# A transformer block with windowed attention and a squared-ReLU feed-forward

A Trainium2 kernel in Tile, and a series of changes to it. Each change is traced through the code, then its result is given.

The kernel normalises 1024 tokens, projects them, runs two kinds of windowed attention, adds the output projection to the residual, applies a squared-ReLU feed-forward and ends with a final norm. The projections and the feed-forward split each fp32 operand into a high and a low part, and `mm3` sums three matmuls of them in PSUM. Both feed-forward multiplications use seven block products per block: `order1` lists those of the first, `prepare1` makes their weight operands ahead of time, and `product1` runs them while `turn()` slips in operand work four times per product. SBUF tiles share rotating tags, mainly `pg` with 35 slots, `pg2` with 10 and `ws` with 3, and the PSUM chains of the first multiplication share three `ab` slots. Data dependencies and slot releases order the engines; tiles of one tag take their slots in the order in which the code first writes them.

## The inputs

The reference program's inputs, by name, type and shape:

~~~text
x: float32 [1, 1024, 1024]
norm1_g: float32 [1, 1024]
w_in: float32 [1, 1024, 2304]
sinks_a: float32 [1, 8]
rel_bias_b: float32 [1, 8, 257]
out_norm_a_g: float32 [1, 512]
out_norm_b_g: float32 [1, 512]
w_out: float32 [1, 1024, 1024]
norm2_g: float32 [1, 1024]
w_ff1: float32 [1, 1024, 4096]
w_ff2: float32 [1, 4096, 1024]
final_norm_g: float32 [1024]
~~~

## The kernel

This version passes the check below. Parts that the changes do not touch are left out, as marked.

~~~python
from contextlib import ExitStack
import concourse.bass as bass
import concourse.tile as tile
from concourse import mybir
from concourse._compat import with_exitstack
from concourse.masks import make_identity
F32 = mybir.dt.float32
F32R = mybir.dt.float32r
AF = mybir.ActivationFunctionType
ALU = mybir.AluOpType
PSUM = bass.MemoryType.PSUM
DRAM = bass.MemoryType.DRAM
P = 128
SEQ = 1024
D = 1024
NK = D // P
TB = SEQ // P
HALF = 512
DFF = 4096
NQ = DFF // (4 * P)
HD = 64
EPS = 1e-6
NEG = -1e30
BIG = 3e38
QA0, KA0, VA0, QB0, KB0, VB0 = 0, 512, 640, 768, 1280, 1792
NPAGES = 35
GQ = 2
AHEAD1 = 2
AT_ONCE = 3
AHEAD2 = 2
LOAD2 = 3
LOOK_AHEAD = 2
START_FILL = 3
A_FILL = 7
B_FILL = (11, 14)
LAST_FILL = ((12, 9), (12, 10))
NEXT_AT = {(4, 2): (1, 2), (6, 4): (1, 1, 2, 2), (10, 4): (1, 3, 4, 7)}
POOL_NORM = ((1, 0), (1, 1))
# ... lines 39 to 56 left out
):
    nc = tc.nc
    cp = ctx.enter_context(tc.tile_pool(name="cp", bufs=1))
    main = ctx.enter_context(tc.tile_pool(name="main", bufs=1))
    cv = ctx.enter_context(tc.tile_pool(name="cv", bufs=1))
    small = ctx.enter_context(tc.tile_pool(name="small", bufs=4))
    dp = ctx.enter_context(tc.tile_pool(name="dp", bufs=1, space=DRAM))
    def f(ap):
        return ap.bitcast(F32)
    def page(shape, name, dt=F32R):
        return main.tile(shape, dt, tag="pg", bufs=NPAGES, name=name)
    def stage(shape, name, dt=F32):
        return main.tile(shape, dt, tag="ws", bufs=3, name=name)
    ident = cp.tile([P, P], F32, name="ident")
    make_identity(nc, ident)
    ones = cv.tile([P, 1], F32, name="ones")
    nc.vector.memset(ones, 1.0)
    eps4 = cv.tile([P, 1], F32, name="eps4")
    nc.vector.memset(eps4, EPS / 4)
    nsink = cv.tile([P, 8], F32, name="nsink")
    psink = cv.tile([P, 8], F32, name="psink")
    ogc = cv.tile([P, 8], F32, name="ogc")
    g1c = cv.tile([P, 8], F32, name="g1c")
    nc.scalar.dma_start(g1c, norm1_g)
    warm = cv.tile([P, 1], F32, name="warm")
    nc.scalar.activation(warm, eps4, AF.Sqrt)
    small.tile([P, 120], F32, tag="pad", bufs=1, name="pad")
    last_load = [None]
    def load(dst, src, mark=False):
        ins = nc.sync.dma_start(dst, src)
        if last_load[0] is not None:
            dep = mybir.DependencyInfo(mybir.DependencyClass.NoSync, mybir.DependencyReason.DATA)
            tc.add_manual_dep(ins.ins, last_load[0], dep, reason="program order")
        if mark:
            last_load[0] = ins.ins.name
    pe_order = {"on": False, "last": None}
    def pe(ins):
        if pe_order["on"]:
            if pe_order["last"] is not None:
                dep = mybir.DependencyInfo(mybir.DependencyClass.NoSync, mybir.DependencyReason.DATA)
                tc.add_manual_dep(ins.ins, pe_order["last"], dep, reason="program order")
            pe_order["last"] = ins.ins.name
    def matmul(*args, **kw):
        pe(nc.tensor.matmul(*args, **kw))
    def transpose(*args):
        pe(nc.tensor.transpose(*args))
    def split_l(engine, lo, full, hi):
        engine.tensor_tensor(lo, full, f(hi), ALU.subtract)
    def rstd(ss, n, width, name, r=None):
        if r is None:
            r = small.tile([P, width], F32, tag=f"rs{width}", name=f"r_{name}")
        u = small.tile([P, width], F32, tag=f"ru{width}", bufs=2, name=f"u_{name}")
        w = small.tile([P, width], F32, tag=f"rw{width}", bufs=2, name=f"w_{name}")
        q = small.tile([P, width], F32, tag=f"rq{width}", bufs=2, name=f"q_{name}")
        nc.scalar.activation(u, ss, AF.Sqrt, bias=eps4, scale=1.0 / (4 * n))
        nc.vector.tensor_scalar(w, ss, 1.0 / (4 * n), EPS / 4, ALU.mult, ALU.add)
        nc.vector.reciprocal(q, u)
        if width == 1:
            nc.vector.tensor_scalar(w, w, q, u, ALU.mult, ALU.add)
        else:
            nc.vector.tensor_tensor(w, w, q, ALU.mult)
            nc.vector.tensor_tensor(w, w, u, ALU.add)
        nc.vector.reciprocal(r, w)
        return r
    def mm3(ps, a, b, start, stop, shared=False):
        matmul(ps, a[0], b[0], start=start, stop=False, skip_group_check=shared)
        matmul(ps, a[0], b[1], start=False, stop=False, skip_group_check=shared)
        matmul(ps, a[1], b[0], start=False, stop=stop, skip_group_check=shared)
    def load_weight(src, shape, name, low_engine, cuts=1, pieces=1):
        st = stage(shape, f"st_{name}")
        w = [page(shape, f"w{hl}_{name}") for hl in range(2)]
        def steps():
            n = shape[1] // cuts
            for i in range(0, shape[1], n):
                load(st[:, i : i + n], src[:, i : i + n])
                for j in range(i, i + n, n // pieces):
                    c = slice(j, j + n // pieces)
                    nc.scalar.activation(w[0][:, c], st[:, c], AF.Copy)
                    split_l(low_engine, w[1][:, c], st[:, c], w[0][:, c])
                yield
        if cuts > 1:
            return w, steps()
        for _ in steps():
            pass
        return w
    def dram(shape, name):
        return dp.tile(shape, F32, tag=name, name=name)
    yd = dram([8, P, 2, 2, HALF], "yd")
    hB = [dram([P, 2, D], f"hB{n}") for n in range(TB // 2)]
    ud = [[dram([P, 2, HALF], f"ud{n}_{p}") for p in range(1, 8)] for n in range(NQ)]
    ap_ = ExitStack()
    sp_ = ExitStack()
    sp = sp_.enter_context(tc.tile_pool(name="sp", bufs=1))
    sps = sp_.enter_context(tc.tile_pool(name="sps", bufs=1, space=PSUM))
    r1 = cv.tile([P, TB], F32, name="r1")
    R1 = page([P, SEQ], "R1", F32)
    xT_src = xT.rearrange("(k p) s -> p k s", p=P)
    nT = [[[page([P, 2, HALF], f"nT{t}{hl}{g}") for g in range(4)] for hl in range(2)] for t in range(2)]
    xs = {}
    def load_xT(t, k):
        if k % 2 == 0:
            xs[t] = sp.tile([P, 2, HALF], F32, tag="xs", bufs=6, name=f"xs{t}{k // 2}")
        src = xs[t][:, k % 2]
        nc.sync.dma_start(src, xT_src[:, k, t * HALF : (t + 1) * HALF])
        gain = g1c[:, k : k + 1]
        hi, lo = (nT[t][hl][k // 2][:, k % 2] for hl in range(2))
        nc.scalar.activation(hi, src, AF.Copy, scale=gain)
        nc.vector.scalar_tensor_tensor(lo, src, gain, f(hi), ALU.mult, ALU.subtract)
    def token_scales(t):
        ss = small.tile([P, 4], F32, tag="ss4", name=f"ss1_{t}")
        for b in range(4):
            tb = 4 * t + b
            xr = sp.tile([P, D], F32, tag="xr", bufs=4, name=f"xr{tb}")
            load(xr, x[tb * P : (tb + 1) * P, :], True)
            nc.scalar.activation(xr, xr, AF.Square, accum_out=ss[:, b : b + 1])
        rstd(ss, D, 4, f"n1_{t}", r1[:, 4 * t : 4 * t + 4])
    def scales_along(t):
        tp = sps.tile([P, HALF], F32, tag="r", bufs=2, name=f"r1_{t}")
        for b in range(4):
            transpose(tp[:, b * P : (b + 1) * P], r1[:, 4 * t + b : 4 * t + b + 1].to_broadcast([P, P]), ident)
        nc.scalar.activation(R1[:, t * HALF : (t + 1) * HALF], tp, AF.Copy)
    def project(acc, w, t, ks=range(NK)):
        for k in ks:
            n = [nT[t][hl][k // 2][:, k % 2, :] for hl in range(2)]
            mm3(acc, (w[0][:, k], w[1][:, k]), n, k == 0, k == NK - 1)
    def place(acc, kind, name, dst, t, low_engine):
        if name == "vA":
            st = page([P, 2, HALF], f"ts_{name}_{t}")
        else:
            st = main.tile([P, 2, HALF], F32R, tag="tst", bufs=2, name=f"ts_{name}_{t}")
        c = slice(t * HALF, (t + 1) * HALF)
        if kind == "v":
            nc.vector.tensor_tensor(f(st[:, 0]), acc, R1[:, c], ALU.mult)
            return lambda *where: turn_v(st, name, dst, t, *where)
        if kind[0] == "q":
            nc.vector.scalar_tensor_tensor(f(st[:, 1]), acc, HD**-0.5, R1[:, c], ALU.mult, ALU.mult)
# ... lines 193 to 204 left out
    def turn_v(st, name, dst, t, psum, tag, bufs):
        tp = psum.tile([P, 4, 2, HD], F32, tag=tag, bufs=bufs, name=f"vt_{name}_{t}")
        for b in range(4):
            transpose(tp[:, b].rearrange("p a c -> p (a c)"), f(st[:, 0, b * P : (b + 1) * P]), ident)
        hi = dst[t][:, :, :, :HD]
        nc.scalar.activation(hi, tp, AF.Copy)
        split_l(nc.vector, dst[t][:, :, :, HD:], tp, hi)
    def proj_weight(c0, name, low_engine, *cuts):
        return load_weight(w_in[:, c0 : c0 + P].rearrange("(k p) c -> p k c", p=P), [P, NK, P], name, low_engine, *cuts)
    def new_q(name):
        return [page([P, SEQ], f"Q{name}{s}") for s in range(2)]
    def new_k(name):
        return [page([P, SEQ], f"K{name}{s}") for s in range(4)]
    def new_v(name):
        return [page([P, 4, 2, 2 * HD], f"V{name}{t}") for t in range(2)]
    def in_proj(c0, kind, name, dst, new):
# ... lines 221 to 223 left out
        for t in range(2):
            acc = aps.tile([P, HALF], F32, tag="w", bufs=3, name=f"ip_{name}_{t}")
# ... lines 226 to 239 left out
    KA, VA, Q = new_k("A"), new_v("A"), new_q("A0")
    first = [("k", KA0, "kA", KA), ("q", QA0, "qA0", Q), ("v", VA0, "vA", VA)]
    def load_steps(plan):
        for work in plan:
            if isinstance(work, int):
                load_xT(0, work)
            else:
                next(work)
# ... lines 248 to 258 left out
    def first_acc(n, t):
        return sps.tile([P, HALF], F32, tag=f"ip{n}{t}", bufs=1, name=f"ip_{first[n][2]}_{t}")
    def first_place(n, t, acc):
        kind, _, name, dst = first[n]
        return place(acc, kind, name, dst, t, nc.vector)
# ... lines 264 to 284 left out
    aps = ap_.enter_context(tc.tile_pool(name="aps", bufs=1, space=PSUM, reuse_waits="tile"))
    at = ap_.enter_context(tc.tile_pool(name="at", bufs=1, reuse_waits="tile"))
    padF = [at.tile([P, 2, 2 * P], F32R, name=f"padF{i}") for i in range(1)]
    padL = [at.tile([P, 2, 2 * P], F32R, name=f"padL{i}") for i in range(2)]
# ... lines 289 to 293 left out
    def window(kind, i):
        nb = min(i, 1 if kind == "A" else 4) + 1
        return i - nb + 1, nb * P
# ... lines 297 to 309 left out
    def exponentials(kind, i, bias, init, S, pr, nm, sm):
        k0, n = window(kind, i)
        w = (2 if kind == "A" else 5) * P
        bs = bias[:, w - n : w]
        if n > 512:
            v = lambda a: a.rearrange("p (a b) -> p a b", a=2)
            nc.vector.tensor_tensor_reduce(v(pr[:, :n]), S[:, :, :320], v(bs), -1.0, init, ALU.add, ALU.min, nm)
        else:
            nc.vector.tensor_tensor_reduce(pr[:, :n], S[:, 0, :n], bs, -1.0, init, ALU.add, ALU.min, nm)
        nc.scalar.activation(pr[:, :n], pr[:, :n], AF.Exp, bias=nm, scale=-1.0, accum_out=sm)
        return k0, n, pr
    def stats(name):
        return [small.tile([P, 4], F32, tag=t, name=f"{t}_{name}") for t in ("nm", "sm", "rc")]
    def split_transposed(tp, T, lo, hi):
        nc.scalar.activation(T[:, 0, lo:hi], tp, AF.Copy)
        split_l(nc.vector, T[:, 1, lo:hi], tp, T[:, 0, lo:hi])
    sq = {}
    class Pair:
        def __init__(self, kind, j, Q, K, V, y=None):
            self.kind, self.j, self.Q, self.K, self.V, self.y = kind, j, Q, K, V, y
            self.m = j if kind == "A" else 4 + j
            self.bias, self.out = [], {}
        def biases(self):
            if self.bias:
                return self.bias
            for s in range(2):
                h = 2 * self.j + s
                b = at.tile([P, 5 * P], F32, tag="bias", bufs=2, name=f"b_{self.kind}{h}")
# ... lines 338 to 347 left out
        def rows(self, t):
            if t not in self.out:
                self.out[t] = (
                    at.tile([P, HALF], F32, tag="Y", bufs=2, name=f"Y{self.m}_{t}"),
                    at.tile([P, HALF], F32, tag="yc", bufs=1, name=f"yc{self.m}_{t}"),
                )
            return self.out[t]
# ... lines 355 to 375 left out
    class UnitA:
        def __init__(self, pair, i0):
            self.pair, self.i0, self.name = pair, i0, f"A{pair.j}_{i0}"
            self.first = [lambda s=s: self.score(s) for s in range(2)]
            self.second = [lambda: self.turn(0), lambda: self.turn(1), lambda: self.apply(0), lambda: self.apply(1)]
            self.P = {}
            self.T = {}
            self.banks = [[x for x in ((i0 - 1, (0,)), (i0 + 1, (1,))) if x[0] >= 0], [(i0, (0, 1))]]
        def score(self, s):
            p, j = self.pair, self.pair.j
            if s == 0:
                self.nm, self.sm, self.rc = stats(self.name)
                self.S = aps.tile([P, 2, 2, 2 * P], F32, tag="S", bufs=2, name=f"S_{self.name}")
            pt = at.tile([P, 5 * P], F32, tag="P", bufs=6, name=f"P_{self.name}_{s}")
# ... lines 390 to 409 left out
        def turn(self, u):
            tp = aps.tile([P, HALF], F32, tag="w", bufs=3, name=f"pt_{self.name}_{u}")
            T = self.T[u] = at.tile([P, 2, HALF], F32R, tag="PT", bufs=3, name=f"T_{self.name}_{u}")
            col = 0
            for kb, qs in self.banks[u]:
                for b in qs:
                    for s in range(2):
                        k0, _, q = self.P[b, s]
                        transpose(tp[:, col : col + P], q[:, (kb - k0) * P : (kb - k0 + 1) * P], ident)
                        col += P
            split_transposed(tp[:, :col], T, 0, col)
        def apply(self, u):
            p = self.pair
            if u == 0:
                self.av = aps.tile([P, 2, 2, P], F32, tag="av", bufs=1, name=f"av_{self.name}")
# ... lines 425 to 446 left out
    class UnitB:
        def __init__(self, pair, s, t):
            self.pair, self.s, self.t, self.h = pair, s, t, 2 * pair.j + s
            self.i0, self.name = 4 * t, f"B{self.h}_{t}"
            self.kbs = list(range(max(0, self.i0 - 4), self.i0 + 4))
            self.first = [lambda b=b: self.score(b) for b in range(4)]
            self.second = [lambda n=n: self.step(n) for n in range(len(self.kbs) + 2)]
            self.P = {}
            self.T = {}
        def score(self, b):
# ... lines 457 to 460 left out
            S = aps.tile([P, 2, 512], F32, tag="S", bufs=2, name=f"S_{self.name}_{b}")
            pt = at.tile([P, 5 * P], F32, tag="P", bufs=6, name=f"P_{self.name}_{b}")
# ... lines 463 to 468 left out
        def step(self, n):
            if n < len(self.kbs):
                self.turn(self.kbs[n])
            if n > 1:
                self.apply(self.kbs[n - 2])
        def span(self, kb):
            return range(max(kb, self.i0), min(kb + 4, self.i0 + 3) + 1)
        def turn(self, kb):
            qs = self.span(kb)
            w = len(qs) * P
            tp = aps.tile([P, HALF], F32, tag="w", bufs=3, name=f"pt_{self.name}_{kb}")
            for n, i in enumerate(qs):
                k0, _, q = self.P[i]
                transpose(tp[:, n * P : (n + 1) * P], q[:, (kb - k0) * P : (kb - k0 + 1) * P], ident)
            c0 = (qs[0] - self.i0) * P
            if w == P:
                front = c0 == 0
                pads = padF if front else padL
                T = pads[pad_count[front] % len(pads)]
                pad_count[front] += 1
                lo = 0 if front else P
                c0 -= lo
                split_transposed(tp[:, :w], T, lo, lo + P)
                w = 2 * P
            else:
                T = at.tile([P, 2, HALF], F32R, tag="PT", bufs=3, name=f"T_{self.name}_{kb}")
                split_transposed(tp[:, :w], T, 0, w)
            self.T[kb] = (T, c0, w)
        def apply(self, kb):
            p = self.pair
            first, last = kb == self.kbs[0], kb == self.kbs[-1]
            if first:
                self.av = aps.tile([P, HALF], F32, tag="av", bufs=1, name=f"av_{self.name}")
            T, c0, w = self.T[kb]
            for hl in range(2):
                matmul(
                    self.av[:, c0 : c0 + w], p.V[kb // 4][:, kb % 4, self.s], T[:, hl, :w],
                    start=first and hl == 0, stop=last and hl == 1, skip_group_check=True,
                )
            if not last:
# ... lines 509 to 513 left out
            if self.s:
                engine = nc.vector if p.m == 7 and self.t == 1 else nc.gpsimd
                engine.tensor_tensor(ym, ym, yc, ALU.add)
                p.finish(self.t)
    def split_y(y, src, m):
        gain = ogc[:, m : m + 1]
        nc.scalar.activation(y[:, 0], src, AF.Copy, scale=gain)
        nc.vector.scalar_tensor_tensor(y[:, 1], src, gain, f(y[:, 0]), ALU.mult, ALU.subtract)
    def new_y(m):
        return [page([P, 2, HALF], f"y{t}_{m}") for t in range(2)]
    def group_rstd(kind, psum, tag, bufs, r):
        ps = psum.tile([P, TB], F32, tag=tag, bufs=bufs, name=f"ss_{kind}")
        for tb in range(TB):
            matmul(ps[:, tb : tb + 1], sq[kind][:, tb * P : (tb + 1) * P], ones, start=True, stop=True)
        return rstd(ps, HALF, TB, f"g{kind}", r)
    nc.vector.tensor_scalar(nsink, psink, -1.0, None, ALU.mult)
    def load_y(m):
        y = new_y(m)
        for t in range(2):
            nc.sync.dma_start(f(y[t]), yd[m, :, t])
        return y
    def out_weight(m):
        return load_weight(w_out[m * P : (m + 1) * P, :], [P, D], f"o{m}", pool, 1, 2)
    hres = {}
    def out_proj_step(ps, ys, ws, q, tb, c):
        y = ys[q][tb // 4][:, :, tb % 4 * P : (tb % 4 + 1) * P]
        mm3(ps, (y[:, 0], y[:, 1]), [v[:, c] for v in ws[q]], q == 0, q == 3)
    class Filler:
        def __init__(self):
            self.queue = []
            self.due = 0.0
        def add(self, name, work, started=False):
            self.queue.append([name, work, started])
        def ready(self, n):
            for item in self.queue[:n]:
                if not item[2]:
                    next(item[1])
                    item[2] = True
        def step(self):
            while self.queue:
                self.ready(2)
                try:
                    next(self.queue[0][1])
                    return
                except StopIteration:
                    self.queue.pop(0)
        def steps(self, n):
            self.due += n
            while self.due >= 1:
                self.due -= 1
                self.step()
        def finish(self, name):
            while any(q[0] == name for q in self.queue):
                self.step()
    def interleave(unit, nexts, n_fill):
        rows = len(unit.second)
        at_row = NEXT_AT.get((rows, len(nexts)), [n * rows // len(nexts) for n in range(len(nexts))])
        done = 0
        for r, work in enumerate(unit.second):
            work()
            while done < len(nexts) and at_row[done] <= r:
                nexts[done]()
                done += 1
            fill.steps(n_fill / rows)
    def out_proj_a():
        ys, ws = [], []
# ... lines 580 to 583 left out
        for tb in range(TB):
            h = hres[tb] = page([P, D], f"h{tb}", F32)
            nc.sync.dma_start(h, x[tb * P : (tb + 1) * P, :])
            for dh in range(2):
                c = slice(dh * HALF, (dh + 1) * HALF)
                ps = aps.tile([P, HALF], F32, tag="w", bufs=3, name=f"op_A_{tb}_{dh}")
                for q in range(4):
                    out_proj_step(ps, ys, ws, q, tb, c)
                    if q == 3:
                        nc.vector.scalar_tensor_tensor(h[:, c], ps, rA[:, tb : tb + 1], h[:, c], ALU.mult, ALU.add)
                    yield
    fill = Filler()
    units = []
    fill.add("A1", ahead_A1, True)
    for j in range(4):
        if j > 1:
            fill.add(f"A{j}", in_proj(QA0 + j * P, "q", f"qA{j}", Qs[j], new_q))
        pair = Pair("A", j, Qs[j], KA, VA)
        units += [(UnitA(pair, i0), f"A{j}", A_FILL) for i0 in range(0, TB, 2)]
    y7 = new_y(7)
    for j in range(4):
        Q, K, V = [], [], []
        fill.add(f"B{j}", in_proj(KB0 + j * P, "k", f"kB{j}", K, new_k))
        fill.add(f"B{j}", in_proj(QB0 + j * P, "q", f"qB{j}", Q, new_q))
        fill.add(f"B{j}", in_proj(VB0 + j * P, "v", f"vB{j}", V, new_v))
        pair = Pair("B", j, Q, K, V, y7 if j == 3 else None)
        units += [(UnitB(pair, s, t), f"B{j}", B_FILL[t] if j < 3 else LAST_FILL[t][s]) for t in range(2) for s in range(2)]
    fill.add("out", out_proj_a())
    ahead = []
    def look_ahead(n):
        while len(ahead) < n and todo:
            unit, name, _ = todo.pop(0)
            fill.finish(name)
            ahead.append(unit)
            yield from unit.first
    todo = list(units)
    ys, ws = [], []
    for n, piece in enumerate(look_ahead(LOOK_AHEAD)):
        piece()
        fill.steps(START_FILL)
        if n == 1:
            turn_last(aps, "w", 3)
# ... lines 626 to 635 left out
    rB = small.tile([P, TB], F32, tag="rB", bufs=1, name="rB")
# ... lines 637 to 641 left out
    mp = mp_.enter_context(tc.tile_pool(name="mp", bufs=1, reuse_waits="tile"))
    mps = mp_.enter_context(tc.tile_pool(name="mps", bufs=1, space=PSUM, reuse_waits="tile"))
    def flat(t):
        return t.rearrange("p a b -> p (a b)")
    def page2(shape, name, dt=F32):
        return mp.tile(shape, dt, tag="pg2", bufs=10, name=name)
    def tst(shape, name):
        return main.tile(shape, F32, tag="tst", bufs=2, name=name)
    def pair_psum(name):
        return mps.tile([P, 2, HALF], F32, tag="ab", bufs=3, name=name)
    g2b = mp.tile([P, D], F32, tag="gb", name="g2b")
    nc.sync.dma_start(g2b, norm2_g.partition_broadcast(P))
    opb = {}
    def out_proj_b(tb, qs):
        if 0 in qs:
            opb[tb] = pair_psum(f"op_B_{tb}")
        for q in qs:
            for dh in range(2):
                out_proj_step(opb[tb][:, dh], ys, ws, q, tb, slice(dh * HALF, (dh + 1) * HALF))
            turn()
    rows = {}
    def rows2(tb, meanwhile=()):
        h = hres.pop(tb)
        ps = flat(opb.pop(tb))
        nc.vector.scalar_tensor_tensor(ps, ps, rB[:, tb : tb + 1], h, ALU.mult, ALU.add)
        ss = small.tile([P, 1], F32, tag="ss", name=f"ss2_{tb}")
        nc.scalar.activation(h, ps, AF.Square, accum_out=ss)
        for work in meanwhile:
            work()
        r = rstd(ss, D, 1, f"n2_{tb}")
        nc.scalar.activation(h, ps, AF.Copy)
        nc.sync.dma_start(hB[tb // 2][:, tb % 2], h)
        if tb % 4 < 2:
            rows[tb] = main.tile([P, 2, HALF], F32, tag="tst", bufs=2, name=f"n2_{tb}")
        else:
            rows[tb] = page([P, 2, HALF], f"n2_{tb}", F32)
        nc.vector.scalar_tensor_tensor(flat(rows[tb]), ps, r, g2b, ALU.mult, ALU.mult)
    X, F, S = {}, {}, {}
    turns = []
    def turn():
        if turns:
            for work in turns.pop(0):
                work()
    def part(n):
        return slice(n * 2 * P, (n + 1) * 2 * P)
    def turned(half, d, n, g):
        tp = mps.tile([P, 2, 2 * P], F32, tag="tp", bufs=2, name=f"tp_{half}{d}_{n}{g}")
        for k in range(2):
            for b in range(2):
                src = rows[4 * half + 2 * n + b][:, d]
                transpose(tp[:, k, b * P : (b + 1) * P], src[:, (2 * g + k) * P : (2 * g + k + 1) * P], ident)
        return tp
    def operand(p, n, g, src, engine):
        if p not in X:
            X[p] = [[page([P, 2, HALF], f"X{p}{hl}{i}") for i in range(2)] for hl in range(2)]
        hi, lo = (X[p][hl][g][:, :, part(n)] for hl in range(2))
        nc.scalar.activation(hi, src, AF.Copy)
        split_l(engine, lo, src, hi)
    def first_half(d, n, g):
        if (d, g) not in F:
            F[d, g] = page2([P, 2, HALF], f"F{d}{g}")
        full = F[d, g][:, :, part(n)]
        nc.scalar.activation(full, turned(0, d, n, g), AF.Copy)
        operand(1 + d, n, g, full, pool)
    held = {}
    def second_half(n, g):
        if g not in S:
            F[2, g] = page([P, 2, HALF], f"F2{g}", F32)
            S[g] = page2([P, 2, HALF], f"S3_{g}", F32)
        a11, _, a22 = (F[d, g][:, :, part(n)] for d in range(3))
        nc.scalar.activation(a22, turned(1, 1, n, g), AF.Copy)
        tp = held[n, g] = turned(1, 0, n, g)
        dve.tensor_tensor(S[g][:, :, part(n)], a11, tp, ALU.subtract)
        dve.tensor_tensor(tp, tp, a22, ALU.add)
    def replace(p, n):
        for g in range(2):
            tp = held[n, g]
            a11, a12, _ = (F[d, g][:, :, part(n)] for d in range(3))
            if p == 6:
                dve.tensor_tensor(tp, tp, a11, ALU.subtract)
            else:
                dve.tensor_tensor(tp, a12, tp, ALU.subtract)
    def banked(p, n):
        for g in range(2):
            operand(p, n, g, held[n, g], dve)
    def combined(p, n):
        for g in range(2):
            operand(p, n, g, (F[2, g] if p == 4 else S[g])[:, :, part(n)], dve)
    def steps(*works):
        turns.append([lambda f=f, a=a: f(*a) for f, *a in works])
    chores = {(0, 6): ((7, 0), (7, 1)), (0, 3): ((4, 0), (4, 1))}
    w1s = {}
    def load1(n, blocks=((0, 0), (0, 1), (1, 0), (1, 1))):
        if n < NQ:
            for kh, j in blocks:
                src = w_ff1[kh * HALF : (kh + 1) * HALF, n * HALF + j * 2 * P : n * HALF + (j + 1) * 2 * P]
                w1s[n, kh, j] = (page1 if j or (n, kh) == (1, 1) else stage)([P, 4, 2 * P], f"w1_{n}_{kh}{j}")
                load(w1s[n, kh, j], src.rearrange("(k p) c -> p k c", p=P))
    def page1(shape, name, dt=F32):
        return page(shape, name, dt)
    def sum_of(a, b, op, name, engine, alloc):
        t = alloc(name)
        engine.tensor_tensor(t, a, b, op)
        return t
    def second_operands(src, made, p, name, engine, alloc):
        if p == 1:
            return src(0, 0)
        if p == 2:
            return src(1, 0)
        if p == 3:
            return src(1, 1)
        a, b = {
            5: lambda: (src(0, 1), src(0, 0)),
            6: lambda: (src(1, 1), made[5]),
            7: lambda: (src(1, 1), src(0, 1)),
            4: lambda: (src(1, 0), made[6]),
        }[p]()
        made[p] = sum_of(a, b, ALU.subtract, name, engine, alloc)
        return made[p]
    def split(full, name, engine, alloc):
        w = [alloc(f"{name}{hl}", hl) for hl in range(2)]
        nc.scalar.activation(w[0], full, AF.Copy)
        split_l(engine, w[1], full, w[0])
        return w
    wops, wsum = {}, {}
    def prepare1(n, p, at):
        if n >= NQ or (n, p) in wops:
            return
        made = wsum.setdefault(n, {})
        second = page2 if at < 2 or at > 4 else page1
        t = second_operands(
            lambda i, j: w1s[n, i, j], made, p, f"T{n}_{p}", dve, lambda name: second([P, 4, 2 * P], name)
        )
        wops[n, p] = split(t, f"W{n}_{p}", pool, lambda name, hl: (second if hl else page1)([P, 4, 2 * P], name, F32R))
    chains = {}
    def product1(n, p):
        a, c = chains.setdefault(n, [None, None])
        if p in (1, 5, 2):
            ps = pair_psum(f"f1_{n}_{p}")
            if p == 1:
                chains[n][0] = ps
            if p == 5:
                chains[n][1] = ps
        else:
            ps = c if p == 3 else a
        hi, lo = wops.pop((n, p))
        for u in range(2):
            cols = slice(u * P, (u + 1) * P)
            for k in range(4):
                x2 = [X[p][hl][k // 2][:, k % 2] for hl in range(2)]
                mm3(ps[:, u], (hi[:, k, cols], lo[:, k, cols]), x2, k == 0 and p in (1, 5, 2), k == 3, True)
                if k % 2:
                    turn()
        kept = saved.setdefault(n, {})
        ps = flat(ps)
        if p in (1, 5, 6):
            if p == 5 and n:
                kept[p] = tst([P, 2 * HALF], f"k{n}_{p}")
            else:
                kept[p] = page2([P, 2 * HALF], f"k{n}_{p}")
            nc.scalar.activation(kept[p], ps, AF.Copy)
            return
        v = tst([P, 2 * HALF], f"v{n}") if p == 4 else kept[{3: 6, 7: 5, 2: 1}[p]]
        if p == 7 or (n, p) == (0, 2):
            dve.tensor_tensor(v, ps, v, ALU.add)
            dve.scalar_tensor_tensor(v, v, 0.0, v, ALU.max, ALU.mult)
        else:
            if p != 4:
                dve.tensor_tensor(ps, ps, v, ALU.add)
            nc.scalar.activation(v, ps, AF.Relu)
            dve.tensor_tensor(v, ps, v, ALU.mult)
        if p != 4:
            put(n, {3: 2, 7: 4, 2: 1}[p], v)
            return
        u00, u01, u11, u10 = kept[1], kept[6], kept[5], v
        dve.tensor_tensor(u11, u10, u11, ALU.add)
        put(n, 5, u11)
        dve.tensor_tensor(u10, u00, u10, ALU.subtract)
        put(n, 7, u10)
        dve.tensor_tensor(u00, u11, u00, ALU.subtract)
        put(n, 6, u00)
        dve.tensor_tensor(u01, u01, u00, ALU.subtract)
        put(n, 3, u01)
    def put(n, p, v):
        nc.sync.dma_start(flat(ud[n][p - 1]), v)
    saved = {}
    order1 = [(0, 1), (0, 2), (1, 1), (1, 2)] + [(0, p) for p in (5, 6, 3, 7)] + [(1, 5), (0, 4)]
    order1 += [(1, p) for p in (6, 3, 7, 4)]
    order1 += [(n, p) for n in range(2, NQ) for p in (1, 5, 6, 3, 7, 2, 4)]
    out_proj_b(0, range(3))
    out_proj_b(1, range(3))
    group_rstd("B", mps, "tp", 2, rB)
    out_proj_b(0, (3,))
    out_proj_b(1, (3,))
    rows2(0)
    rows2(1)
    load1(0)
    for tb in range(2, TB):
        if tb in (3, 5):
            for d in range(2):
                for g in range(2):
                    steps((first_half, d, tb // 4, g))
        if tb == 7:
            steps((second_half, 0, 0))
            steps()
            steps((second_half, 0, 1))
            steps((banked, 5, 0))
        out_proj_b(tb, range(4))
        rows2(tb, [lambda: replace(6, 0)] if tb == 7 else ())
        if tb in (4, 5):
            prepare1(0, tb - 3, tb - 4)
        if tb == 5:
            load1(1, ((0, 0),))
    prepare1(1, 1, 2)
    load1(1, ((0, 1), (1, 0), (1, 1)))
    banked(6, 0)
    replace(3, 0)
    banked(3, 0)
    for _ in range(7):
        steps()
    steps((second_half, 1, 0))
    steps()
    steps((second_half, 1, 1))
    steps((banked, 5, 1), (replace, 6, 1))
    steps((banked, 6, 1))
    steps((replace, 3, 1))
    steps((banked, 3, 1))
    u2s, w2s = {}, {}
    def load2u(n, p):
        u2s[n, p] = page([P, 2, HALF], f"u{n}_{p}", F32)
        nc.sync.dma_start(u2s[n, p], ud[n][p - 1])
    def load2w(n, i, j):
        if (n, i, j) not in w2s:
            w2s[n, i, j] = page([P, 2, HALF], f"w2_{n}_{i}{j}", F32)
            src = w_ff2[n * HALF + i * 2 * P : n * HALF + (i + 1) * 2 * P, j * HALF : (j + 1) * HALF]
            nc.sync.dma_start(w2s[n, i, j], src.rearrange("(a p) c -> p a c", p=P))
        return w2s[n, i, j]
# ... lines 879 to 881 left out
    order2 = []
    for g in range(NQ // GQ):
        for p in (1, 5, 6, 3, 7, 2, 4) if g < NQ // GQ - 1 else (1, 2, 5, 6, 3, 7, 4):
            order2 += [(g, p, g * GQ + n) for n in range(GQ)]
    def fetch2(at):
        if at < len(order2):
            _, p, n = order2[at]
            load2u(n, p)
            for ij in reads[p]:
                load2w(n, *ij)
    ops2, made_b, ready2 = {}, {}, set()
    def prepare2(at):
        if at >= len(order2) or order2[at][1:] in ready2:
            return
        _, p, n = order2[at]
        ready2.add((p, n))
        high = lambda name, hl: (page if at <= 3 * GQ else page3)([P, 2, HALF], name, F32R)
        third = lambda name, hl: stage([P, 2, HALF], name, F32R) if hl and at > AHEAD2 else high(name, hl)
        temp = lambda name: page([P, 2, HALF], name, F32)
        a = u2s.pop((n, p))
        b = second_operands(lambda i, j: w2s[n, i, j], made_b.setdefault(n, {}), p, f"Z{n}_{p}", dve, temp)
        ops2[n, p] = split(a, f"U{n}_{p}", pool if p in (1, 2, 3, 4) else dve, high), split(b, f"V{n}_{p}", dve, third)
    for at, (n, p) in enumerate(order1):
        if p == 3 and n > 0:
            load1(n + 1)
        ahead1 = at + (AHEAD1 + 1 if at < AT_ONCE else AHEAD1)
        if ahead1 < len(order1):
            prepare1(*order1[ahead1], ahead1)
        product1(n, p)
        for work in chores.get((n, p), ()):
            combined(*work)
        if n == NQ - 1:
            if p == 6:
                for i in range(LOAD2):
                    fetch2(i)
            if p in (3, 7, 2):
                prepare2({3: 0, 7: 1, 2: 2}[p])
    mp_.close()
    fp = ctx.enter_context(tc.tile_pool(name="fp", bufs=1, reuse_waits="tile"))
    fps = ctx.enter_context(tc.tile_pool(name="fps", bufs=1, space=PSUM, reuse_waits="tile"))
    def page3(shape, name, dt=F32):
        return fp.tile(shape, dt, tag="pg3", bufs=10, name=name)
    acc = {}
    def load_acc(i, j):
        for n in range(2):
            acc[i, j, n] = page([P, 2, HALF], f"C{i}{j}{n}", F32)
            nc.sync.dma_start(acc[i, j, n], hB[2 * i + n][:, :, j * HALF : (j + 1) * HALF])
    gfb = fp.tile([P, D], F32, tag="gb", name="gfb")
    banks, gains = {}, []
    def product2(g, p, n):
        first, last = n == g * GQ, n == (g + 1) * GQ - 1
        chain = "a" if p in (1, 6, 7, 4) else "b" if p == 2 else "c"
        if first and p in (1, 5, 2) and (g, p) != (0, 5):
            for ch in ("a", "c") if (g, p) == (0, 1) else chain:
                banks[ch] = [
                    fps.tile([P, 2, HALF], F32, tag=f"{'ab'[(ch != 'a') ^ g % 2]}{b}", bufs=1, name=f"f2_{g}_{ch}_{b}")
                    for b in range(2)
                ]
        ps = banks[chain]
        (uh, ul), (wh, wl) = ops2.pop((n, p))
        for q in range(4):
            c = slice(q * P, (q + 1) * P)
            for i in range(2):
                mm3(
                    ps[q // 2][:, q % 2], (uh[:, i, c], ul[:, i, c]), (wh[:, i], wl[:, i]),
                    first and i == 0 and p in (1, 5, 2), last and i == 1, True,
                )
        return last
    into = {1: (0, 0), 5: (1, 1), 6: (0, 1), 3: (0, 1), 7: (1, 1), 2: (0, 0), 4: (1, 0)}
    def add_up(p, q2):
        ps = banks["a" if p in (1, 6, 7, 4) else "b" if p == 2 else "c"][q2]
        c = acc[(*into[p], q2)]
        nc.vector.tensor_tensor(flat(c), flat(ps), flat(c), ALU.add)
    def final(tb):
        i, n, b = tb // 4, tb % 4 // 2, tb % 2
        h = [acc[i, j, n][:, b] for j in range(2)]
        tmp = page([P, D], f"fo_{tb}", F32)
        cs = [slice(j * HALF, (j + 1) * HALF) for j in range(2)]
        last = tb == 7
        base = eps4
        u, w, q, r = (small.tile([P, 1], F32, tag=f"{t}f", name=f"{t}f_{tb}") for t in "uwqr")
        for j in (1, 0):
            ss = small.tile([P, 1], F32, tag="ssf", bufs=6, name=f"ssf_{tb}_{j}")
            nc.scalar.activation(tmp[:, cs[j]], h[j], AF.Square, accum_out=ss)
            if j or last:
                (pool if j else dve).tensor_tensor(tmp[:, cs[j]], h[j], gfb[:, cs[j]], ALU.mult)
            if j:
                base = small.tile([P, 1], F32, tag="bsf", bufs=4, name=f"bsf_{tb}")
                dve.tensor_scalar(base, ss, 1.0 / (4 * D), EPS / 4, ALU.mult, ALU.add)
        nc.scalar.activation(u, ss, AF.Sqrt, bias=base, scale=1.0 / (4 * D))
        dve.tensor_scalar(w, ss, 1.0 / (4 * D), base, ALU.mult, ALU.add)
        yield
        dve.reciprocal(q, u)
        dve.tensor_scalar(w, w, q, u, ALU.mult, ALU.add)
        dve.reciprocal(r, w)
        if last:
            dve.tensor_scalar(tmp[:, cs[0]], tmp[:, cs[0]], r, None, ALU.mult)
        else:
            dve.scalar_tensor_tensor(tmp[:, cs[0]], h[0], r, gains[0][:, cs[0]], ALU.mult, ALU.mult)
        nc.scalar.activation(tmp[:, cs[1]], tmp[:, cs[1]], AF.Copy, scale=r)
        for j in range(2):
# ... lines 983 to 985 left out
    def start_final(tb):
        finals.append(final(tb))
        next(finals[-1])
    def end_final():
        next(finals.pop(0))
    for at, (g, p, n) in enumerate(order2[:-GQ]):
        fetch2(at + LOAD2)
        prepare2(at + AHEAD2)
        if at in (0, 1, 3, 5):
            load_acc(*into[{0: 1, 1: 5, 3: 6, 5: 4}[at]])
        if at == 6:
            nc.sync.dma_start(gfb, final_g.partition_broadcast(P))
        if product2(g, p, n):
            for q2 in range(2):
                add_up(p, q2)
        if (g, p) == (NQ // GQ - 1, 3) and n % GQ == GQ - 1:
            gains.append(fps.tile([P, D], F32, tag=f"{'ab'[1 ^ g % 2]}0", bufs=1, name="gains"))
            nc.scalar.activation(gains[0], gfb, AF.Copy)
        if (g, p) == (NQ // GQ - 1, 7):
            tb = 2 * (n % GQ)
            start_final(tb)
# ... lines 1007 to 1010 left out
    for q in (0, 2, 1, 3):
        for n in range(n0, n0 + GQ):
            (uh, ul), (wh, wl) = ops2[n, p]
            c = slice(q * P, (q + 1) * P)
            for i in range(2):
                mm3(banks["a"][q // 2][:, q % 2], (uh[:, i, c], ul[:, i, c]), (wh[:, i], wl[:, i]), False, n > n0 and i == 1, True)
        h = acc[1, 0, q // 2][:, q % 2]
        nc.vector.tensor_tensor(h, banks["a"][q // 2][:, q % 2], h, ALU.add)
        if finals:
            end_final()
        start_final(4 + q)
    end_final()
_INS = [
# ... lines 1024 to 1042 left out
def build(arrays):
    import concourse.bacc as _bacc
    nc = _bacc.Bacc("TRN2", target_bir_lowering=False, num_devices=1)
    args = [nc.dram_tensor(f"in_{n}_dram", arrays[n].shape, F32, kind="ExternalInput").ap() for n in _INS]
    args.append(nc.dram_tensor("out_0_dram", (SEQ, D), F32, kind="ExternalOutput").ap())
    with tile.TileContext(nc, schedule_with_timeline_sim=True) as tc:
        kernel_body(tc, *args)
    return nc
def kernel(**inputs):
    from concourse.bass_utils import run_bass_kernel_spmd as _run
    arrays = _lay_out(inputs)
    nc = build(arrays)
    r = _run(nc, [{f"in_{n}_dram": v for n, v in arrays.items()}], core_ids=[0])
    return r.results[0]["out_0_dram"].reshape(1, SEQ, D)
~~~

## The check

Each version is built for the chip and then run in the instruction-level simulator with its race detector on. The run must end, and the outputs must be finite and agree with the reference within bounds. A version can fail by a data race (a PSUM bank conflict among them), a semaphore race, a deadlock, NaN or inf, wrong values, a read of memory that it has not written, or a refusal by the build. The simulator fills memory that was never written with NaN and refuses most reads of bytes that still belong to an earlier tile. Tile gives a tile its slot at its first write; tiles of one tag take their slots in the order in which the code first writes them, while other ready work may be reordered; a deadlock over slots is found when the kernel is built.

## Change 1, to the kernel above

~~~diff
--- before.py
+++ after.py
@@ -660,14 +660,12 @@
                 out_proj_step(opb[tb][:, dh], ys, ws, q, tb, slice(dh * HALF, (dh + 1) * HALF))
             turn()
     rows = {}
-    def rows2(tb, meanwhile=()):
+    def rows2(tb):
         h = hres.pop(tb)
         ps = flat(opb.pop(tb))
         nc.vector.scalar_tensor_tensor(ps, ps, rB[:, tb : tb + 1], h, ALU.mult, ALU.add)
         ss = small.tile([P, 1], F32, tag="ss", name=f"ss2_{tb}")
         nc.scalar.activation(h, ps, AF.Square, accum_out=ss)
-        for work in meanwhile:
-            work()
         r = rstd(ss, D, 1, f"n2_{tb}")
         nc.scalar.activation(h, ps, AF.Copy)
         nc.sync.dma_start(hB[tb // 2][:, tb % 2], h)
@@ -703,39 +701,34 @@
         full = F[d, g][:, :, part(n)]
         nc.scalar.activation(full, turned(0, d, n, g), AF.Copy)
         operand(1 + d, n, g, full, pool)
-    held = {}
     def second_half(n, g):
         if g not in S:
             F[2, g] = page([P, 2, HALF], f"F2{g}", F32)
-            S[g] = page2([P, 2, HALF], f"S3_{g}", F32)
+            S[g] = [(page if g else page2)([P, 2, HALF], f"S{i}_{g}", F32) for i in range(4)]
         a11, _, a22 = (F[d, g][:, :, part(n)] for d in range(3))
         nc.scalar.activation(a22, turned(1, 1, n, g), AF.Copy)
-        tp = held[n, g] = turned(1, 0, n, g)
-        dve.tensor_tensor(S[g][:, :, part(n)], a11, tp, ALU.subtract)
-        dve.tensor_tensor(tp, tp, a22, ALU.add)
-    def replace(p, n):
-        for g in range(2):
-            tp = held[n, g]
-            a11, a12, _ = (F[d, g][:, :, part(n)] for d in range(3))
-            if p == 6:
-                dve.tensor_tensor(tp, tp, a11, ALU.subtract)
-            else:
-                dve.tensor_tensor(tp, a12, tp, ALU.subtract)
-    def banked(p, n):
-        for g in range(2):
-            operand(p, n, g, held[n, g], dve)
+        a21 = turned(1, 0, n, g)
+        s1, _, s3, _ = (v[:, :, part(n)] for v in S[g])
+        dve.tensor_tensor(s1, a21, a22, ALU.add)
+        dve.tensor_tensor(s3, a11, a21, ALU.subtract)
     def combined(p, n):
         for g in range(2):
-            operand(p, n, g, (F[2, g] if p == 4 else S[g])[:, :, part(n)], dve)
+            s1, s2, s3, s4 = (v[:, :, part(n)] for v in S[g])
+            a11, a12, a22 = (F[d, g][:, :, part(n)] for d in range(3))
+            if p == 6:
+                dve.tensor_tensor(s2, s1, a11, ALU.subtract)
+            if p == 3:
+                dve.tensor_tensor(s4, a12, s2, ALU.subtract)
+            operand(p, n, g, {5: s1, 6: s2, 3: s4, 7: s3, 4: a22}[p], dve)
     def steps(*works):
         turns.append([lambda f=f, a=a: f(*a) for f, *a in works])
-    chores = {(0, 6): ((7, 0), (7, 1)), (0, 3): ((4, 0), (4, 1))}
+    chores = {(0, 1): ((6, 0),), (0, 2): ((5, 1), (6, 1)), (1, 1): ((3, 0), (3, 1)), (0, 5): ((7, 0), (7, 1)), (0, 6): ((4, 0), (4, 1))}
     w1s = {}
     def load1(n, blocks=((0, 0), (0, 1), (1, 0), (1, 1))):
         if n < NQ:
             for kh, j in blocks:
                 src = w_ff1[kh * HALF : (kh + 1) * HALF, n * HALF + j * 2 * P : n * HALF + (j + 1) * 2 * P]
-                w1s[n, kh, j] = (page1 if j or (n, kh) == (1, 1) else stage)([P, 4, 2 * P], f"w1_{n}_{kh}{j}")
+                w1s[n, kh, j] = (page1 if j else stage)([P, 4, 2 * P], f"w1_{n}_{kh}{j}")
                 load(w1s[n, kh, j], src.rearrange("(k p) c -> p k c", p=P))
     def page1(shape, name, dt=F32):
         return page(shape, name, dt)
@@ -802,7 +795,7 @@
             nc.scalar.activation(kept[p], ps, AF.Copy)
             return
         v = tst([P, 2 * HALF], f"v{n}") if p == 4 else kept[{3: 6, 7: 5, 2: 1}[p]]
-        if p == 7 or (n, p) == (0, 2):
+        if p == 7:
             dve.tensor_tensor(v, ps, v, ALU.add)
             dve.scalar_tensor_tensor(v, v, 0.0, v, ALU.max, ALU.mult)
         else:
@@ -825,8 +818,8 @@
     def put(n, p, v):
         nc.sync.dma_start(flat(ud[n][p - 1]), v)
     saved = {}
-    order1 = [(0, 1), (0, 2), (1, 1), (1, 2)] + [(0, p) for p in (5, 6, 3, 7)] + [(1, 5), (0, 4)]
-    order1 += [(1, p) for p in (6, 3, 7, 4)]
+    order1 = [(0, 1), (0, 2), (1, 1)] + [(0, p) for p in (5, 6, 3, 7)] + [(1, 5), (0, 4)]
+    order1 += [(1, p) for p in (6, 3, 7, 2, 4)]
     order1 += [(n, p) for n in range(2, NQ) for p in (1, 5, 6, 3, 7, 2, 4)]
     out_proj_b(0, range(3))
     out_proj_b(1, range(3))
@@ -842,30 +835,23 @@
                 for g in range(2):
                     steps((first_half, d, tb // 4, g))
         if tb == 7:
-            steps((second_half, 0, 0))
-            steps()
-            steps((second_half, 0, 1))
-            steps((banked, 5, 0))
+            for g in range(2):
+                steps((second_half, 0, g))
+                steps()
         out_proj_b(tb, range(4))
-        rows2(tb, [lambda: replace(6, 0)] if tb == 7 else ())
+        rows2(tb)
         if tb in (4, 5):
             prepare1(0, tb - 3, tb - 4)
         if tb == 5:
             load1(1, ((0, 0),))
     prepare1(1, 1, 2)
     load1(1, ((0, 1), (1, 0), (1, 1)))
-    banked(6, 0)
-    replace(3, 0)
-    banked(3, 0)
-    for _ in range(7):
+    combined(5, 0)
+    for _ in range(4):
         steps()
-    steps((second_half, 1, 0))
-    steps()
-    steps((second_half, 1, 1))
-    steps((banked, 5, 1), (replace, 6, 1))
-    steps((banked, 6, 1))
-    steps((replace, 3, 1))
-    steps((banked, 3, 1))
+    for g in range(2):
+        steps((second_half, 1, g))
+        steps()
     u2s, w2s = {}, {}
     def load2u(n, p):
         u2s[n, p] = page([P, 2, HALF], f"u{n}_{p}", F32)
@@ -932,7 +918,7 @@
         first, last = n == g * GQ, n == (g + 1) * GQ - 1
         chain = "a" if p in (1, 6, 7, 4) else "b" if p == 2 else "c"
         if first and p in (1, 5, 2) and (g, p) != (0, 5):
-            for ch in ("a", "c") if (g, p) == (0, 1) else chain:
+            for ch in ("c", "a") if (g, p) == (0, 1) else chain:
                 banks[ch] = [
                     fps.tile([P, 2, HALF], F32, tag=f"{'ab'[(ch != 'a') ^ g % 2]}{b}", bufs=1, name=f"f2_{g}_{ch}_{b}")
                     for b in range(2)
~~~

The change replaces the PSUM-held sums (`held`, `replace`, `banked`) with four sum tiles per `g` in `S`, computes operands through `combined` from new `chores`, moves (1, 2) later in `order1`, and returns `w1_1_10` to `stage`. Two things are to be checked: whether both halves of each `X[p]` are written before `product1` reads them, and whether the `pg`, `pg2` and `ws` slots can be freed in first-write order.

`X[1]` and `X[2]` come from `first_half`, whose last four steps run at `tb` 5. `combined(5, 0)` follows both `second_half(0, g)`. Each `product1` takes four turns: (0, 1) takes the four empty ones, and (0, 2) takes `second_half(1, 0)` and `second_half(1, 1)`. `chores` then write (6, 0) after (0, 1), (5, 1) and (6, 1) after (0, 2), both halves of 3 after (1, 1), of 7 after (0, 5) and of 4 after (0, 6). The readers (0, 5), (0, 6), (0, 3), (0, 7) and (0, 4) stand later in `order1`, so both halves are written first.

In code order `pg` holds 26 tiles before the loop and reaches exactly 35 at `W0_61`, `X311`, `X711` and `X411`; spent weights and sums leave between them. `pg2` peaks at 9 of 10.

In `ws`, `w1_1_10` waits behind `w1_0_00`, `w1_0_10` and `w1_1_00`. The last reader of `w1_0_00` is `T0_5`, made at `at` 0 as the 27th page. No page before it reads `w1_1_10`, whose first reader (1, 2) is prepared at `at` 10. So the slot comes free.

Verdict: it passes the check.

Result: the version passed the check.

## Change 2, on top of change 1

~~~diff
--- before.py
+++ after.py
@@ -795,7 +795,7 @@
             nc.scalar.activation(kept[p], ps, AF.Copy)
             return
         v = tst([P, 2 * HALF], f"v{n}") if p == 4 else kept[{3: 6, 7: 5, 2: 1}[p]]
-        if p == 7:
+        if p == 7 or (n, p) == (0, 2):
             dve.tensor_tensor(v, ps, v, ALU.add)
             dve.scalar_tensor_tensor(v, v, 0.0, v, ALU.max, ALU.mult)
         else:
@@ -818,9 +818,11 @@
     def put(n, p, v):
         nc.sync.dma_start(flat(ud[n][p - 1]), v)
     saved = {}
-    order1 = [(0, 1), (0, 2), (1, 1)] + [(0, p) for p in (5, 6, 3, 7)] + [(1, 5), (0, 4)]
-    order1 += [(1, p) for p in (6, 3, 7, 2, 4)]
-    order1 += [(n, p) for n in range(2, NQ) for p in (1, 5, 6, 3, 7, 2, 4)]
+    order1 = [(0, 1), (0, 2), (1, 1), (1, 2)] + [(0, p) for p in (5, 6, 3, 7, 4)]
+    order1 += [(1, p) for p in (5, 6, 3, 7, 4)]
+    prepared1 = order1[:3] + [order1[4], order1[3]] + order1[5:]
+    more = [(n, p) for n in range(2, NQ) for p in (1, 5, 6, 3, 7, 2, 4)]
+    order1, prepared1 = order1 + more, prepared1 + more
     out_proj_b(0, range(3))
     out_proj_b(1, range(3))
     group_rstd("B", mps, "tp", 2, rB)
@@ -918,7 +920,7 @@
         first, last = n == g * GQ, n == (g + 1) * GQ - 1
         chain = "a" if p in (1, 6, 7, 4) else "b" if p == 2 else "c"
         if first and p in (1, 5, 2) and (g, p) != (0, 5):
-            for ch in ("c", "a") if (g, p) == (0, 1) else chain:
+            for ch in ("a", "c") if (g, p) == (0, 1) else chain:
                 banks[ch] = [
                     fps.tile([P, 2, HALF], F32, tag=f"{'ab'[(ch != 'a') ^ g % 2]}{b}", bufs=1, name=f"f2_{g}_{ch}_{b}")
                     for b in range(2)
~~~

The change moves (1, 2) forward and (0, 4) before (1, 5) in `order1`, builds a list `prepared1`, squares (0, 2) through SBUF, and swaps the order of `banks`. Two things are to be checked: whether `w1_1_10` can get its `ws` slot in the order in which `prepare1` is called, and whether each `f1` tile finds one of the three `ab` slots free.

`w1_0_00`, `w1_0_10` and `w1_1_00` fill the three `ws` slots when `load1(1, ((0, 1), (1, 0), (1, 1)))` wants a fourth for `w1_1_10`. By `second_operands` their last readers are `T0_5`, `T0_4` and `T1_5`. The loop still calls `prepare1(*order1[ahead1], ahead1)`, so `prepared1` does not steer it: `at` 0 prepares (1, 2) and `at` 1 prepares (0, 5), both with `page1`.

`W1_20` is first written by a copy that reads `w1_1_10`, so it waits for that load, and the load waits for a `ws` slot. `T0_5` has the tag `pg` and follows `W1_20` in it, so `w1_0_00` stays. `T0_4` needs `T0_6`, which needs `T0_5`, so `w1_0_10` stays. `T1_5` follows `T0_6` in `pg2`, so `w1_1_00` stays. Three slots are held, none can be returned, and the circle closes.

The `ab` slots hold: `f1_1_2` follows `f1_0_2`, `f1_0_5` follows `f1_1_2`, and `f1_1_5` comes after (0, 3) and (0, 4) close their chains. The build deadlocks over `ws`.

Verdict: it deadlocks.

Result: the version deadlocked.

~~~text
DeadlockException: Deadlock detected!
Tile w1_1_10_5113 (needed by I-5114, InstDMACopy from kernel.py::86) is waiting for a slot of tag 'ws' of pool 'main' (bufs=3); all of that tag's slots are held by w1_0_00_4731, w1_0_10_4735, w1_1_00_4987.
If the tiles on a line above must be live at the same time, raise bufs= for their tag or give some of them another tag.
  line 1042, in kernel: nc = build(arrays)
  line 1036, in build: with tile.TileContext(nc, schedule_with_timeline_sim=True) as tc:
~~~

## Change 3, on top of change 1

~~~diff
--- before.py
+++ after.py
@@ -728,7 +728,7 @@
         if n < NQ:
             for kh, j in blocks:
                 src = w_ff1[kh * HALF : (kh + 1) * HALF, n * HALF + j * 2 * P : n * HALF + (j + 1) * 2 * P]
-                w1s[n, kh, j] = (page1 if j else stage)([P, 4, 2 * P], f"w1_{n}_{kh}{j}")
+                w1s[n, kh, j] = (page1 if j or (n, kh) == (1, 1) else stage)([P, 4, 2 * P], f"w1_{n}_{kh}{j}")
                 load(w1s[n, kh, j], src.rearrange("(k p) c -> p k c", p=P))
     def page1(shape, name, dt=F32):
         return page(shape, name, dt)
@@ -795,7 +795,7 @@
             nc.scalar.activation(kept[p], ps, AF.Copy)
             return
         v = tst([P, 2 * HALF], f"v{n}") if p == 4 else kept[{3: 6, 7: 5, 2: 1}[p]]
-        if p == 7:
+        if p == 7 or (n, p) == (0, 2):
             dve.tensor_tensor(v, ps, v, ALU.add)
             dve.scalar_tensor_tensor(v, v, 0.0, v, ALU.max, ALU.mult)
         else:
@@ -918,7 +918,7 @@
         first, last = n == g * GQ, n == (g + 1) * GQ - 1
         chain = "a" if p in (1, 6, 7, 4) else "b" if p == 2 else "c"
         if first and p in (1, 5, 2) and (g, p) != (0, 5):
-            for ch in ("c", "a") if (g, p) == (0, 1) else chain:
+            for ch in ("a", "c") if (g, p) == (0, 1) else chain:
                 banks[ch] = [
                     fps.tile([P, 2, HALF], F32, tag=f"{'ab'[(ch != 'a') ^ g % 2]}{b}", bufs=1, name=f"f2_{g}_{ch}_{b}")
                     for b in range(2)
~~~

The change takes `w1_1_10` from the `pg` tag instead of `ws`, adds (0, 2) to the branch of `product1` that sums into SBUF, and creates the first `banks` tiles in the order a, c. Two things are to be checked: whether the 35 `pg` slots suffice with `w1_1_10` held until its last reader, and whether `kept[1]` for (0, 2) holds the same value that `put` and later sums expect.

`w1_1_10` is first written between `w1_1_01` and `w1_1_11` and last read when `prepare1` builds `T1_4` at `at` 11. With it 27 `pg` tiles are live before the loop. In code order four tiles would then be a 36th: `W0_61`, `X311`, `X711` and `X411`. In each case the next product returns pages and needs none written later: (0, 2) returns `W0_20`, (0, 5) returns `W0_50` and `W0_51`, (0, 6) returns `W0_60` and `W0_61`, (0, 3) returns `W0_30`. Their `X` operands are complete by then, so 35 slots suffice.

`kept[1]` of n 0 is the copy made by (0, 1). The old branch forms `ps` plus `v` in PSUM and multiplies that sum by its `Relu`. The new one puts the sum in `v` and then takes `max` with 0.0 times `v`. Both leave the sum times its positive part in the same tile, which `put` sends and `u00` reads at (0, 4).

The first `banks` tiles carry four different tags, `a0`, `a1`, `b0` and `b1`, so none of them waits for another's slot.

Verdict: it passes the check.

Result: the version passed the check.

## Change 4, on top of change 1

~~~diff
--- before.py
+++ after.py
@@ -26,7 +26,7 @@
 NPAGES = 35
 GQ = 2
 AHEAD1 = 2
-AT_ONCE = 3
+AT_ONCE = 4
 AHEAD2 = 2
 LOAD2 = 3
 LOOK_AHEAD = 2
@@ -705,24 +705,19 @@
         if g not in S:
             F[2, g] = page([P, 2, HALF], f"F2{g}", F32)
             S[g] = [(page if g else page2)([P, 2, HALF], f"S{i}_{g}", F32) for i in range(4)]
-        a11, _, a22 = (F[d, g][:, :, part(n)] for d in range(3))
+        a11, a12, a22 = (F[d, g][:, :, part(n)] for d in range(3))
         nc.scalar.activation(a22, turned(1, 1, n, g), AF.Copy)
         a21 = turned(1, 0, n, g)
-        s1, _, s3, _ = (v[:, :, part(n)] for v in S[g])
+        s1, s2, s3, s4 = (v[:, :, part(n)] for v in S[g])
         dve.tensor_tensor(s1, a21, a22, ALU.add)
         dve.tensor_tensor(s3, a11, a21, ALU.subtract)
-    def combined(p, n):
-        for g in range(2):
-            s1, s2, s3, s4 = (v[:, :, part(n)] for v in S[g])
-            a11, a12, a22 = (F[d, g][:, :, part(n)] for d in range(3))
-            if p == 6:
-                dve.tensor_tensor(s2, s1, a11, ALU.subtract)
-            if p == 3:
-                dve.tensor_tensor(s4, a12, s2, ALU.subtract)
-            operand(p, n, g, {5: s1, 6: s2, 3: s4, 7: s3, 4: a22}[p], dve)
+        dve.tensor_tensor(s2, s1, a11, ALU.subtract)
+        dve.tensor_tensor(s4, a12, s2, ALU.subtract)
+    def combined(p, n, g):
+        src = F[2, g] if p == 4 else S[g][{5: 0, 6: 1, 7: 2, 3: 3}[p]]
+        operand(p, n, g, src[:, :, part(n)], dve)
     def steps(*works):
         turns.append([lambda f=f, a=a: f(*a) for f, *a in works])
-    chores = {(0, 1): ((6, 0),), (0, 2): ((5, 1), (6, 1)), (1, 1): ((3, 0), (3, 1)), (0, 5): ((7, 0), (7, 1)), (0, 6): ((4, 0), (4, 1))}
     w1s = {}
     def load1(n, blocks=((0, 0), (0, 1), (1, 0), (1, 1))):
         if n < NQ:
@@ -761,7 +756,7 @@
         if n >= NQ or (n, p) in wops:
             return
         made = wsum.setdefault(n, {})
-        second = page2 if at < 2 or at > 4 else page1
+        second = page2 if at < 2 or at > 5 else page1
         t = second_operands(
             lambda i, j: w1s[n, i, j], made, p, f"T{n}_{p}", dve, lambda name: second([P, 4, 2 * P], name)
         )
@@ -818,8 +813,8 @@
     def put(n, p, v):
         nc.sync.dma_start(flat(ud[n][p - 1]), v)
     saved = {}
-    order1 = [(0, 1), (0, 2), (1, 1)] + [(0, p) for p in (5, 6, 3, 7)] + [(1, 5), (0, 4)]
-    order1 += [(1, p) for p in (6, 3, 7, 2, 4)]
+    order1 = [(0, 1), (0, 2), (1, 1), (1, 2)] + [(0, p) for p in (5, 6, 3, 7, 4)]
+    order1 += [(1, p) for p in (5, 6, 3, 7, 4)]
     order1 += [(n, p) for n in range(2, NQ) for p in (1, 5, 6, 3, 7, 2, 4)]
     out_proj_b(0, range(3))
     out_proj_b(1, range(3))
@@ -837,7 +832,6 @@
         if tb == 7:
             for g in range(2):
                 steps((second_half, 0, g))
-                steps()
         out_proj_b(tb, range(4))
         rows2(tb)
         if tb in (4, 5):
@@ -846,12 +840,16 @@
             load1(1, ((0, 0),))
     prepare1(1, 1, 2)
     load1(1, ((0, 1), (1, 0), (1, 1)))
-    combined(5, 0)
-    for _ in range(4):
-        steps()
     for g in range(2):
-        steps((second_half, 1, g))
-        steps()
+        steps((combined, 5, 0, g), (combined, 6, 0, g))
+    steps()
+    steps()
+    for g in range(2):
+        steps((second_half, 1, g), (combined, 5, 1, g), (combined, 6, 1, g))
+    steps()
+    for p in (3, 7, 4):
+        for n in range(2):
+            steps((combined, p, n, 0), (combined, p, n, 1))
     u2s, w2s = {}, {}
     def load2u(n, p):
         u2s[n, p] = page([P, 2, HALF], f"u{n}_{p}", F32)
@@ -894,8 +892,6 @@
         if ahead1 < len(order1):
             prepare1(*order1[ahead1], ahead1)
         product1(n, p)
-        for work in chores.get((n, p), ()):
-            combined(*work)
         if n == NQ - 1:
             if p == 6:
                 for i in range(LOAD2):
~~~

The change computes all four sums in `second_half`, moves every `combined` call from `chores` onto `turns`, brings (1, 2) forward in `order1`, and raises `AT_ONCE` to 4. Two things are to be checked: whether the `pg` slots suffice for the operands `X[3]`, `X[7]` and `X[4]` made earlier, and whether `w1_1_10` can get a `ws` slot when `prepare1(1, 2)` precedes `prepare1(0, 5)`.

`X[3]` starts on the fourth turn of (0, 2); `X[7]` and `X[4]` start within (1, 1). Once (1, 1) has read its weights, 34 pages are live before `X[7]`: twenty of `X`, `F20`, `F21`, `S2_1`, four `w1` pages, `W1_20`, `W1_21`, `T0_6`, `W0_50`, `W0_51`, `W0_60` and `W0_61`. Eight more are wanted. (1, 2), (0, 5) and (0, 6) need neither `X[7]` nor `X[4]` and return six; `S2_1` returns one after `X[7]`. That makes 35, so the page count by itself holds.

In `ws`, `w1_0_00`, `w1_0_10` and `w1_1_00` fill three slots, and `w1_1_10` waits. `at` 0 prepares (1, 2) and `at` 1 prepares (0, 5), both in `pg`. The first write of `W1_20` reads `w1_1_10`. `T0_5`, last reader of `w1_0_00`, follows `W1_20` in `pg`. `T0_4`, last reader of `w1_0_10`, needs `T0_6`, which needs `T0_5`. `T1_5`, last reader of `w1_1_00`, follows `T0_4` in `pg2`. No slot can be returned, and the build deadlocks.

Verdict: it deadlocks.

Result: the version deadlocked.

~~~text
DeadlockException: Deadlock detected!
Tile w1_1_10_5117 (needed by I-5118, InstDMACopy from kernel.py::86) is waiting for a slot of tag 'ws' of pool 'main' (bufs=3); all of that tag's slots are held by w1_0_00_4731, w1_0_10_4735, w1_1_00_4987.
If the tiles on a line above must be live at the same time, raise bufs= for their tag or give some of them another tag.
  line 1036, in kernel: nc = build(arrays)
  line 1030, in build: with tile.TileContext(nc, schedule_with_timeline_sim=True) as tc:
~~~

## Change 5, on top of change 1

~~~diff
--- before.py
+++ after.py
@@ -705,24 +705,19 @@
         if g not in S:
             F[2, g] = page([P, 2, HALF], f"F2{g}", F32)
             S[g] = [(page if g else page2)([P, 2, HALF], f"S{i}_{g}", F32) for i in range(4)]
-        a11, _, a22 = (F[d, g][:, :, part(n)] for d in range(3))
+        a11, a12, a22 = (F[d, g][:, :, part(n)] for d in range(3))
         nc.scalar.activation(a22, turned(1, 1, n, g), AF.Copy)
         a21 = turned(1, 0, n, g)
-        s1, _, s3, _ = (v[:, :, part(n)] for v in S[g])
+        s1, s2, s3, s4 = (v[:, :, part(n)] for v in S[g])
         dve.tensor_tensor(s1, a21, a22, ALU.add)
         dve.tensor_tensor(s3, a11, a21, ALU.subtract)
-    def combined(p, n):
-        for g in range(2):
-            s1, s2, s3, s4 = (v[:, :, part(n)] for v in S[g])
-            a11, a12, a22 = (F[d, g][:, :, part(n)] for d in range(3))
-            if p == 6:
-                dve.tensor_tensor(s2, s1, a11, ALU.subtract)
-            if p == 3:
-                dve.tensor_tensor(s4, a12, s2, ALU.subtract)
-            operand(p, n, g, {5: s1, 6: s2, 3: s4, 7: s3, 4: a22}[p], dve)
+        dve.tensor_tensor(s2, s1, a11, ALU.subtract)
+        dve.tensor_tensor(s4, a12, s2, ALU.subtract)
+    def combined(p, n, g):
+        src = F[2, g] if p == 4 else S[g][{5: 0, 6: 1, 7: 2, 3: 3}[p]]
+        operand(p, n, g, src[:, :, part(n)], dve)
     def steps(*works):
         turns.append([lambda f=f, a=a: f(*a) for f, *a in works])
-    chores = {(0, 1): ((6, 0),), (0, 2): ((5, 1), (6, 1)), (1, 1): ((3, 0), (3, 1)), (0, 5): ((7, 0), (7, 1)), (0, 6): ((4, 0), (4, 1))}
     w1s = {}
     def load1(n, blocks=((0, 0), (0, 1), (1, 0), (1, 1))):
         if n < NQ:
@@ -795,7 +790,7 @@
             nc.scalar.activation(kept[p], ps, AF.Copy)
             return
         v = tst([P, 2 * HALF], f"v{n}") if p == 4 else kept[{3: 6, 7: 5, 2: 1}[p]]
-        if p == 7:
+        if p == 7 or (n, p) == (0, 2):
             dve.tensor_tensor(v, ps, v, ALU.add)
             dve.scalar_tensor_tensor(v, v, 0.0, v, ALU.max, ALU.mult)
         else:
@@ -818,8 +813,8 @@
     def put(n, p, v):
         nc.sync.dma_start(flat(ud[n][p - 1]), v)
     saved = {}
-    order1 = [(0, 1), (0, 2), (1, 1)] + [(0, p) for p in (5, 6, 3, 7)] + [(1, 5), (0, 4)]
-    order1 += [(1, p) for p in (6, 3, 7, 2, 4)]
+    order1 = [(0, 1), (0, 2), (1, 1)] + [(0, p) for p in (5, 6, 3, 7, 4)]
+    order1 += [(1, p) for p in (5, 6, 3, 7, 2, 4)]
     order1 += [(n, p) for n in range(2, NQ) for p in (1, 5, 6, 3, 7, 2, 4)]
     out_proj_b(0, range(3))
     out_proj_b(1, range(3))
@@ -837,7 +832,6 @@
         if tb == 7:
             for g in range(2):
                 steps((second_half, 0, g))
-                steps()
         out_proj_b(tb, range(4))
         rows2(tb)
         if tb in (4, 5):
@@ -846,12 +840,16 @@
             load1(1, ((0, 0),))
     prepare1(1, 1, 2)
     load1(1, ((0, 1), (1, 0), (1, 1)))
-    combined(5, 0)
-    for _ in range(4):
-        steps()
     for g in range(2):
-        steps((second_half, 1, g))
-        steps()
+        steps((combined, 5, 0, g), (combined, 6, 0, g))
+    steps()
+    steps()
+    for g in range(2):
+        steps((second_half, 1, g), (combined, 5, 1, g), (combined, 6, 1, g))
+    steps()
+    for p in (3, 7, 4):
+        for n in range(2):
+            steps((combined, p, n, 0), (combined, p, n, 1))
     u2s, w2s = {}, {}
     def load2u(n, p):
         u2s[n, p] = page([P, 2, HALF], f"u{n}_{p}", F32)
@@ -894,8 +892,6 @@
         if ahead1 < len(order1):
             prepare1(*order1[ahead1], ahead1)
         product1(n, p)
-        for work in chores.get((n, p), ()):
-            combined(*work)
         if n == NQ - 1:
             if p == 6:
                 for i in range(LOAD2):
~~~

The change computes all four sums in `second_half`, moves the `combined` calls from `chores` onto `turns`, places (0, 4) before (1, 5) in `order1`, and sums (0, 2) into SBUF. Two things are to be checked: whether the 35 `pg` slots can hold `X[3]`, `X[7]` and `X[4]` at their earlier first writes, and whether each `X[p]` is complete before the `product1` that reads it.

Before the loop 24 pages of `pg` are live. Three for (0, 5) and eight of `X[5]` and `X[6]` make 35. `W0_61` then waits for a page of (0, 2), which returns `W0_20`; the turns there also return `n2_6`, `n2_7`, `S0_1` and `S1_1`, and `X[3]` brings 35 again. `W0_30` waits for (1, 1), which returns `W1_10` and `W1_11`; `S3_1` leaves too. Now 33 are live, and `X[7]` and `X[4]` add eight. (0, 5), (0, 6) and (0, 3) read neither and return five weight pages, and `S2_1` leaves after `X[7]`: 33 + 8 - 6 = 35. The slots suffice. `pg2` reaches 10 of 10 with the four sums of `S[0]`, and (0, 1) returns `W0_11` before `k0_1` needs a slot. In `ws`, `T0_5` is still made at `at` 0 and returns `w1_0_00` before any tile reads `w1_1_10`.

`product1` takes four turns. (0, 1) writes the first halves of `X[5]` and `X[6]`. (0, 2) runs `second_half(1, g)`, then their second halves, then the first half of `X[3]`. (1, 1) finishes `X[3]`, writes all of `X[7]` and half of `X[4]`; the first turn of (0, 5) finishes `X[4]`. The readers (0, 5), (0, 6), (0, 3), (0, 7) and (0, 4) have indices 3 to 7, each after its operand's last turn.

Verdict: it passes the check.

Result: the version passed the check.
